# A change to a kernel

A Trainium2 kernel in raw Bass. Each change is traced through the code before it is run; then its result is given, and at the end why.

## The inputs

From the reference program:

~~~python
D_MODEL = 1024
BATCH = 1
SEQ = 512
DEPTH = 1
POOL_WINDOWS = (2, 4, 8, 16)
POOL_GROUPS = len(POOL_WINDOWS)
POOL_GROUP_W = 128
POOL_W = POOL_GROUPS * POOL_GROUP_W
N_HEADS = 8
HEAD_DIM = 64
N_KV_GROUPS = 2
HEADS_PER_GROUP = N_HEADS // N_KV_GROUPS
ATTN_W = N_HEADS * HEAD_DIM
KV_W = N_KV_GROUPS * HEAD_DIM
N_KV_SLOTS = 6
N_NSA_BRANCHES = 3
CMP_BLOCK = 32
CMP_STRIDE = 16
CMP_HIDDEN = 128
SEL_BLOCK = 64
N_SELECT = 16
WINDOW = 512
QUERY_CHUNK = 16
ROPE_THETA = 500000.0
ROT_DIM = HEAD_DIM // 4
N_MERGE = 2
D_FF = 2816
CONV_WIDTH = 3
IN_W = POOL_W + ATTN_W + N_KV_SLOTS * KV_W + N_HEADS * N_NSA_BRANCHES + N_MERGE * D_MODEL
RMS_EPS = 1e-6
NEG_INF = -1e30
SEL_FORCE = 1e9
DEPTH_2 = 2
MIX_WIDTH = D_MODEL
CONV_A_WIDTH = MIX_WIDTH // 4
DIFF_WIDTH = MIX_WIDTH // 2
CONF_WIDTH = MIX_WIDTH - CONV_A_WIDTH - DIFF_WIDTH
N_DIFF_HEADS = 4
DIFF_HEAD_DIM = DIFF_WIDTH // (2 * N_DIFF_HEADS)
DIFF_V_DIM = 2 * DIFF_HEAD_DIM
SHORT_CONV_K = 3
CONF_CONV_K = 31
def setup_inputs(seed=0):
    out = dict(first_inputs(seed))
    for name, value in second_inputs(seed + 1).items():
        if name != "x":
            out[name + "_2"] = value
    return out
def setup_inputs(seed=0):
    import zlib
    import numpy as np
    out = dict(_drawn_inputs(seed))
    spreads = {}
    factors = {'q_norm_g': 8.0,
     'k_norm_g': 8.0,
     'conv_b': 7.972,
     'glu_b_2': 8.0,
     'conf_dw_b_2': 4.279,
     'conf_ln_g_2': 21.213,
     'conf_ln_b_2': 22.175,
     'lam_k1_2': 5.535,
     'lam_k2_2': 8.0,
     'diff_subln_g_2': 5.237,
     'ffn_norm_g_2': 3.651,
     'final_norm_g_2': 7.992}
    for name, (base, spread) in spreads.items():
        noise = np.random.default_rng([zlib.crc32(name.encode()), seed]).standard_normal(out[name].shape)
        drawn = base * np.exp(spread * noise) if base else spread * noise
        out[name] = jnp.asarray(drawn.astype(out[name].dtype))
    for name, factor in factors.items():
        out[name] = (out[name] * factor).astype(out[name].dtype)
    return out
~~~

## The kernel

This version passes the check below. Parts that the changes do not touch are left out, as marked.

~~~python
from contextlib import ExitStack
from itertools import chain
import numpy as np
import concourse.bass as bass
from concourse import mybir
ALU = mybir.AluOpType
ACT = mybir.ActivationFunctionType
AX = mybir.AxisListType
F32 = mybir.dt.float32
F32R = mybir.dt.float32r
BF16 = mybir.dt.bfloat16
I32 = mybir.dt.int32
P = 128
S = 512
NT = S // P
# ... lines 16 to 48 left out
T_IN, N_IN = 15, 15
# ... lines 50 to 52 left out
T_MIX, N_MIX = 3 * KD, 4 * KD
T_OUT = KD
T_UP = 2 * KF
T_DOWN = DOWN_CHUNKS * KD
T_BLOCK1 = T_IN + T_MIX + T_OUT + T_UP + T_DOWN
# ... lines 58 to 62 left out
T_ALL = T_BLOCK1 + LAYERS * T_LAYER
# ... lines 64 to 76 left out
class Count:
    def __init__(self, const, terms=()):
        self.const, self.terms = const, tuple(terms)
    def __add__(self, n):
        return Count(self.const + n, self.terms)
    def loop(self, reg, step):
        return Count(self.const, self.terms + ((reg, step),))
    def half(self):
        assert all(s % 2 == 0 for _, s in self.terms)
        return Count(self.const // 2, [(r, s // 2) for r, s in self.terms])
    def even(self):
        assert all(s % 2 == 0 for _, s in self.terms)
        return self.const % 2
    def value(self, times=1):
        v = self.const * times
        for r, s in self.terms:
            v = r * (s * times) + v
        return v
    def low(self):
        return self.const
def qk_tile(n):
    return n - 4 if 4 <= n < 8 else n - 8 if 12 <= n < 16 else None
def layer_slots(n):
    for half in range(2):
        s = 2 * n + half
        yield s, [(h, s - HEAD_SLOT - 4 * h) for h in range(4) if 0 <= s - HEAD_SLOT - 4 * h <= 10]
def wait(eng, sem, count, times=1):
    if count.low() > 0:
        eng.wait_ge(sem, count.value(times))
def build(nc, x, positions, positions2, weights, par1, par2, consts, masks, masks2, w1, w2, pool_w, out):
    ctx = ExitStack()
# ... lines 108 to 118 stand in the diff
            return ctx.enter_context(nc.semaphore(name))
        xs = sb("xs", [P, KD, S])
        xh = sb("xh", [P, KD, S], F32R)
        xl = sb("xl", [P, KD, S], F32R)
# ... lines 123 to 125 left out
        cos = sb("cos", [P, S])
        sin = sb("sin", [P, S])
# ... lines 128 to 130 left out
        sqacc = sb("sqacc", [P, S])
        ybuf = sb("ybuf", [P, 2, S])
        BIG = top[0]
        UNIT = 4 * S
        assert BIG % UNIT == 0
        def big(name, unit, shape, dt=F32):
            size = int(np.prod(shape[1:])) * 4
            assert unit * UNIT + size <= 48 * UNIT, name
            return at(name, shape, dt, BIG + unit * UNIT)
        top[0] = BIG + 44 * UNIT
# ... lines 141 to 143 left out
        tmp2 = sb("tmp2", [P, 528])
        tmp3 = sb("tmp3", [P, 528])
        small2_at = top[0]
# ... lines 147 to 153 left out
        assert top[0] <= nc.sbuf_usable_end, (top[0], nc.sbuf_usable_end)
# ... lines 155 to 195 left out
        outs = at("outs", [P, 2, KD, HALF], F32, base + 4 * KD * S)
        lastx = at("lastx", [P, POOL_TILES, HALF], F32, base + 8 * KD * S)
# ... lines 198 to 201 left out
        kk = big("kk", 8, [P, 2, S])
        vt = big("vt", 10, [P, 2, NT, P])
        qall = big("qall", 12, [P, 4, S])
        cmp_p = big("cmp_p", 47, [P, 8, 32])
        cmp_pt = big("cmp_pt", 44, [64, S])
        cmsk = at("cmsk", [P, P + 256], BF16, BIG + 47 * UNIT + UNIT // 2)
        identb = cmsk[:, 0:P]
        identl = at("identl", [P, P], BF16, small2_at)[:, :]
# ... lines 210 to 214 left out
        cosp = big("cosp", 40, [P, 2, S])
# ... lines 216 to 220 left out
        pol = big("pol", 32, [P, 4, S], F32R)
        nh = big("nh", 36, [P, 4, S], F32R)
        nl = big("nl", 40, [P, 4, S], F32R)
        mh = big("mh", 0, [P, KD, S], F32R)
# ... lines 225 to 230 stand in the diff
        acp = big("acp", 7, [P, 2 + S])
        lv = big("lv", 9, [P, 4, NT, P])
        lq = big("lq", 13, [P, 2, S])
        lk = big("lk", 15, [P, 2, S])
# ... lines 235 to 256 left out
        ROT, POOLB, TR, STAT, BC, OUT = bank[2], bank[3], bank[4], bank[5], bank[6], bank[7]
# ... lines 258 to 261 left out
        HALF_OUT = [G[(N_BLOCK1 + LAYERS * N_LAYER - 1) % 2], TR]
        HALF_BC = [BC, OUT]
        NP = 2 * NU
        stored = sem("stored")
        raw_landed = [sem(f"raw_landed{i}") for i in range(2)]
# ... lines 267 to 272 stand in the diff
        turn1_landed = [sem(f"turn1_landed{i}") for i in range(2)]
        turn_landed = [sem(f"turn_landed{i}") for i in range(2)]
        hi_ready = sem("hi_ready")
        lo_ready = sem("lo_ready")
        chunk_done = sem("chunk_done")
        half_done = sem("half_done")
        tile_out = sem("tile_out")
        xh_ready = sem("xh_ready")
        xl_ready = sem("xl_ready")
        stat_ready = sem("stat_ready")
        root_ready = sem("root_ready")
        recip_ready = sem("recip_ready")
        bc_ready = sem("bc_ready")
        bc_read = sem("bc_read")
        sq_ready = sem("sq_ready")
        rot_in = sem("rot_in")
        rot_ready = sem("rot_ready")
        rot_read = sem("rot_read")
        vg_psum = sem("vg_psum")
        tr_read = sem("tr_read")
        sine_done = sem("sine_done")
        ready = {n: sem(n) for n in (
            "sq8_ready", "sq_summed", "tables", "blk_ready", "hid_psum", "hid_ready", "cmp_psum", "cmp_copied", "vct_psum", "vct_ready",
            "pool_in", "pool_psum", "pool_hi", "pool_lo",
            "s_psum", "max_ready", "exp_ready", "p_ready", "pt_psum", "pt_ready", "o_psum",
            "o_hi", "o_lo", "c_psum", "c_sub", "c_exp", "c_probs", "c_tpsum", "c_tready",
            "mix_sig", "mix_sum", "mix_hi", "mix_lo",
# ... lines 300 to 306 stand in the diff
            return slice(start, start + n) if isinstance(start, int) else bass.ds(start, n)
        def raw_slot(t):
            v = t.value()
            return raw[:, cols((v % 4) * (CB * P), CB * P)]
        t0 = Count(0)
        @block.sync
        def _(sp):
# ... lines 314 to 341 left out
            for c in range(2):
                sp.wait_ge(tile_out, c + 3)
                for g in range(2):
                    for half in range(2):
                        sp.dma_start(shifted[half * 64:(half + 1) * 64, c, g, :],
                                     kvraw[g * 64:(g + 1) * 64, c, 16 * half:16 * half + 16 * N_CMP])\
                            .then_inc(shift_landed, 16)
            def loads(start, end):
                trips = (end - start) // 4
                with sp.Fori(0, trips) as r:
                    for c in range(4):
                        slot, odd = (start + c) % 4, (start + c) % 2
                        t = Count(start + c).loop(r, 4)
                        chunk, landed, split = t.value(), t.half().value(16), (t + -3).value()
# ... lines 356 to 361 left out
                for t in range(start + 4 * trips, end):
                    load(t, t)
            def turn_halves(l, i):
                sp.wait_ge(R["rope_in"], 8 * l + i + 1)
                if i >= 2:
                    sp.wait_ge(rot_read, 7 + 8 * l + i - 1)
# ... lines 368 to 370 left out
            def turn_small(i):
                sp.wait_ge(rot_in, i + 1)
                if i >= 2:
                    sp.wait_ge(rot_read, i - 1)
# ... lines 375 to 387 left out
            for l in range(LAYERS):
                T = T_BLOCK1 + l * T_LAYER
# ... lines 390 to 404 left out
            for m in range(0, KD, 2):
                sp.wait_ge(R["out_ready"], m + 2)
                store(0, m)
            for m in (2, 4, 0, 6):
                if m < POOL_TILES:
                    sp.wait_ge(R["pool_out"], POOL_TILES)
                else:
                    sp.wait_ge(R["out_ready"], KD + m + 2 - POOL_TILES)
# ... lines 413 to 415 left out
        def _(pool):
            def rest(t):
                v = t.value()
                pool.wait_ge(hi_ready, (t + 1).value())
                part = CB * P // 4
                for h in range(4):
                    two = cols((v % 2) * (CB * P) + h * part, part)
                    x_ = pool.tensor_tensor(wl[:, :, :].rearrange("p s n -> p (s n)")[:, two],
                                            raw[:, cols((v % 4) * (CB * P) + h * part, part)],
                                            wh[:, :, :].rearrange("p s n -> p (s n)")[:, two].bitcast(F32),
                                            ALU.subtract)
                x_.then_inc(lo_ready, 1)
            def first_rest():
                part = CB * P // 4
                pool.wait_ge(R["first_hi"], 1)
                for h in range(4):
                    if h == 2:
                        pool.wait_ge(hi_ready, 1)
                    at_ = slice(h * part, (h + 1) * part)
                    x_ = pool.tensor_tensor(wl[:, 0, at_], raw[:, at_], wh[:, 0, at_].bitcast(F32), ALU.subtract)
                    if h == 1:
# ... lines 437 to 444 stand in the diff
                    if k == 0:
                        pool.tensor_scalar(conv[:, 1, :], cpad[:, 1, 0:S], c2("dw_w", TAPS), c2("dw_b", 1),
                                           ALU.mult, ALU.add)
                    else:
                        pool.drain()
                        pool.wait_ge(R["tap_prod"], Count(k).loop(l, TAPS - 1).value())
                        pool.tensor_tensor(conv[:, 1, :], conv[:, 1, :], tprod[:, k % 4, :], ALU.add)\
                            .then_inc(R["tap_added"], 1)
                done = 0
                for n in range(T_LIN):
                    if n == 6:
                        pool.wait_ge(R["glu_out"], Count(1).loop(l, 1).value())
                    rest(T + n)
# ... lines 458 to 461 left out
                with pool.Fori(T_LIN, T_LAYER) as t:
                    rest(T.loop(t, 1))
            pool.wait_ge(R["rstd_out"], 1)
            for m in range(POOL_TILES):
                pool.tensor_tensor(outs[:, 1, m, :], lastx[:, m, :], rstd[:, HALF:S], ALU.mult)\
                    .then_inc(R["pool_out"], 1)
        @block.tensor
        def _(pe):
# ... lines 470 to 527 left out
            def group(t, kh, kl, feed, feed_sem, hooks):
                for c in range(4):
                    s = (t + c).even()
                    pe.wait_ge(hi_ready, (t + (c + 1)).value())
                    for kk in range(2):
                        k = 2 * c + kk
                        pe.wait_ge(feed_sem, (feed + (k + 1)).value())
                        for a in range(4):
                            w = wh[:, s, (4 * kk + a) * P:(4 * kk + a + 1) * P]
# ... lines 537 to 541 left out
                    for kk in range(2):
                        for a in range(4):
                            i = mm(X4[a][:, :], wl[:, s, (4 * kk + a) * P:(4 * kk + a + 1) * P], kh(2 * c + kk),
                                   start=False, stop=c == 3 and kk == 1)
# ... lines 546 to 548 left out
            def first_group(hooks):
                def highs(c, kk):
                    k = 2 * c + kk
                    pe.wait_ge(xl_ready, k + 1)
                    for a in range(4):
                        w = wh[:, c % 2, (4 * kk + a) * P:(4 * kk + a + 1) * P]
                        mm(X4[a][:, :], w, xh[:, k, :], start=k == 0, stop=False)
                        mm(X4[a][:, :], w, xl[:, k, :], start=False, stop=False)
                def lows(c, kk):
                    for a in range(4):
                        x_ = mm(X4[a][:, :], wl[:, c % 2, (4 * kk + a) * P:(4 * kk + a + 1) * P],
                                xh[:, 2 * c + kk, :], start=False, stop=c == 3 and kk == 1)
                    return x_
                for c in range(4):
                    pe.wait_ge(*((hi_ready, c + 1) if c else (R["first_hi"], 1)))
# ... lines 564 to 569 left out
                    pe.wait_ge(*((lo_ready, c + 1) if c else (R["first_lo"], 1)))
# ... lines 571 to 606 left out
            def stats(u, src, cols_, n=P, per=1, tiles=NT, start=lambda i: True):
                for i in range(tiles):
                    lists = src(i)
                    for a, s_ in enumerate(lists):
# ... lines 611 to 618 left out
            def x_stats(u, feed):
                pe.wait_ge(xl_ready, (feed + KD).value())
                stats(u, lambda i: [sqacc[:, i * P:(i + 1) * P]], one)
# ... lines 622 to 639 left out
            def compress(c, half):
                if half == 0:
# ... lines 642 to 645 left out
                for l in range(8 * half, 8 * half + 8):
                    x_ = mm(POOLB[:, 0:2 * N_CMP], w1t[c][:, l, :],
                            blk[c][:, l, :, :].rearrange("p g n -> p (g n)"), start=l == 0, stop=l == 15)
                if half:
# ... lines 650 to 676 left out
            def first_stats():
                pe.wait_ge(par_landed, 16 * 2)
                pe.wait_ge(R["sq_summed"], 1)
                stats(Count(0), lambda i: [sqacc[:, i * P:(i + 1) * P]], one)
            pe.wait_ge(R["warm"], 1)
            for _ in range(WARM):
                mm(BC[:, 0:P], tmp2[:, 0:P], tmp2[:, P:2 * P], start=True, stop=True)
# ... lines 684 to 689 left out
            def vg_highs(c, i):
                for kk, k in enumerate(VG_BLOCKS[c]):
                    w = wh[:, (T_VG + c) % 2, kk * VG_COLS:(kk + 1) * VG_COLS]
                    mm(VG[i][:, 0:VG_COLS], xh[:, k, i * P:(i + 1) * P], w, start=k == 0, stop=False)
                    mm(VG[i][:, 0:VG_COLS], xl[:, k, i * P:(i + 1) * P], w, start=False, stop=False)
            def vg_lows(c, i):
                for kk, k in enumerate(VG_BLOCKS[c]):
                    x_ = mm(VG[i][:, 0:VG_COLS], xh[:, k, i * P:(i + 1) * P],
                            wl[:, (T_VG + c) % 2, kk * VG_COLS:(kk + 1) * VG_COLS], start=False, stop=k == KD - 1)
# ... lines 699 to 721 left out
            SB = [ROT, POOLB]
# ... lines 723 to 734 left out
                for _ in range(n):
                    next(filler)
            def score(p):
                j, b, i = p // 8, p // 4 % 2, p % 4
# ... lines 739 to 747 stand in the diff
                    pe.wait_ge(R["c_tready"], j)
                else:
                    pe.wait_ge(tr_read, 1)
                    pe.wait_ge(rot_read, 7)
                    pe.wait_ge(cmsk_landed, 16)
                mm(TR[:, 0:256], identb, cmp_mask, start=True, stop=False)
                for i in range(NT):
                    x_ = mm(TR[:, i * 64:(i + 1) * 64], qall[:, j, i * P:(i + 1) * P], kct, start=False,
# ... lines 756 to 815 left out
            def out_and_ffn(tb, nb, ysrc, y_ready, u, feed):
# ... lines 817 to 827 left out
                with pe.Fori(0, KF - 5) as r:
# ... lines 829 to 836 left out
            def down(tb, nb, h_lo, pairs_=KD // 2):
                with pe.Fori(0, pairs_) as r:
# ... lines 839 to 843 left out
            def last_down(tb, nb, h_lo):
# ... lines 845 to 851 left out
                def half_spread(h):
# ... lines 853 to 859 left out
                    if h == 1:
                        for i in range(2, 4):
                            x_ = pe.transpose(ROT[:, i * P:(i + 1) * P], s_recip[:, i:i + 1].to_broadcast([P, P]), ident)
                        x_.then_inc(R["pool_bc"], 1)
                def highs(c, h):
                    part = slice(HALF * h, HALF * (h + 1))
# ... lines 866 to 869 left out
                def lows(c, h):
                    part, blocks = slice(HALF * h, HALF * (h + 1)), min(CB, KF - CB * c)
# ... lines 872 to 881 left out
                for h in range(2):
                    for c in range(1, DOWN_CHUNKS):
# ... lines 884 to 887 left out
                        if h == 1 and c == 1:
                            pe.wait_ge(R["last_sum"], 1)
# ... lines 890 to 899 left out
                    if h == 0:
                        x_.then_inc(R["half_tile"], 1)
# ... lines 902 to 904 left out
                pe.wait_ge(R["last_sq"], 2)
# ... lines 906 to 913 left out
            for l in range(LAYERS):
# ... lines 915 to 978 left out
                def slot(n, half):
                    s, steps = list(layer_slots(n))[half]
# ... lines 981 to 998 left out
                vgroup(T + 8, N, {(c, half): lambda c=c, half=half: slot(8 + c, half)
                                  for c in range(4) for half in range(2)})
# ... lines 1001 to 1009 left out
        def _(act):
            def copy(o, i, scale=1.0):
                return act.activation(o, i, ACT.Copy, scale=scale)
            def head(t):
                s = t.even()
                act.wait_ge(raw_landed[s], (t.half() + 1).value(16))
                wait(act, chunk_done, t + -1)
                copy(wh[:, s, :], raw_slot(t)).then_inc(hi_ready, 1)
            def root(u, n, parts=P, scale=1.0, eps=EPS, plain=False, bias=None):
                act.wait_ge(stat_ready, (u + 1).value())
                wait(act, recip_ready, u)
                o, i = s_root[0:parts, 0:n], STAT[0:parts, 0:n]
                if plain:
                    copy(o, i, scale=scale).then_inc(root_ready, 1)
                else:
                    act.activation(o, i, ACT.Sqrt, scale=scale,
                                   bias=bias if bias is not None else eps_ap(eps)[0:parts, :])\
# ... lines 1027 to 1031 left out
            def feed(m, k, g, n):
                act.wait_ge(tile_out, (n + 1).value())
                wait(act, xl_ready, k + -1)
                if g is not None:
                    copy(flat(xh)[:, cols(m * S, S)], flat(xs)[:, cols(m * S, S)], scale=g)
                act.activation(sq[:, k.even(), :], flat(xs)[:, cols(m * S, S)], ACT.Square).then_inc(xh_ready, 1)
            def first_feed(i):
                act.wait_ge(x_landed[i], 16)
                for m in (2 * i, 2 * i + 1):
                    copy(xh[:, m, :], xs[:, m, :], scale=c1("mix_g", m)).then_inc(xh_ready, 1)
# ... lines 1042 to 1044 left out
            act.wait_ge(R["zeroed"], 1)
            copy(small[:, 190:191], small[:, 191:192])
            act.wait_ge(gains_landed, 16)
            act.wait_ge(x_landed[0], 16)
            copy(xh[:, 0, :], xs[:, 0, :], scale=c1("mix_g", 0)).then_inc(xh_ready, 1)
            act.wait_ge(raw_landed[0], 16)
            copy(wh[:, 0, 0:S], raw[:, 0:S]).then_inc(R["first_hi"], 1)
            copy(xh[:, 1, :], xs[:, 1, :], scale=c1("mix_g", 1)).then_inc(xh_ready, 1)
            copy(wh[:, 0, S:CB * P], raw[:, S:CB * P]).then_inc(hi_ready, 1)
# ... lines 1054 to 1064 left out
            def sine(i):
                o, a = ((sin, red), (cos, redb), (sin2, red2[0]), (cos2, red2[1]))[i]
                act.wait_ge(R["tables"], i + 1)
                act.activation(o[:, :], a[:, 0:S], ACT.Sin).then_inc(sine_done, 1)
            def pool_head(i):
                g = 3 - i
                act.wait_ge(R["pool_psum"], i + 1)
                copy(poh[:, g, :], MIXB[i][:, :], scale=c1("pool_scale", g)).then_inc(R["pool_hi"], 1)
            def vg_out(i, done, count, out_sem):
                act.wait_ge(done, count)
                copy(vt[:, :, i, :], VG[i][:, 0:2 * P].rearrange("p (b d) -> p b d", b=2), scale=row_rstd[:, i:i + 1])
# ... lines 1076 to 1080 left out
                    act.wait_ge(R["cmp_psum"], c)
                act.activation(hid, POOLB[:, 0:2 * N_CMP], ACT.Silu).then_inc(R["hid_ready"], 1)
            def tile_square(m, taken):
                act.wait_ge(tile_out, taken)
# ... lines 1085 to 1090 stand in the diff
            tile_square(3, 2)
            tile_root(2)
            act.wait_ge(chunk_done, 5)
            head(Count(6))
# ... lines 1095 to 1102 left out
            for n in range(6, N_IN):
                act.wait_ge(chunk_done, n + 1)
                head(Count(n + 2))
                if n < 9:
                    tile_root(n - 1)
                if n < 8:
# ... lines 1109 to 1114 stand in the diff
                    act.wait_ge(R["vct_psum"], 1)
                    copy(vct, BC[0:64, 0:P]).then_inc(R["vct_ready"], 1)
                    root(Count(7), 2, parts=32, scale=1.0 / 64)
                if n == 13:
# ... lines 1119 to 1121 left out
                if n == 13:
                    act.wait_ge(R["row_scale"], 1)
# ... lines 1124 to 1128 left out
            SB = [ROT, POOLB]
# ... lines 1130 to 1132 left out
            def exps(p):
                n = (p % 4 + 1) * P
                for g in range(2):
# ... lines 1136 to 1139 left out
                    act.activation(probs[:, e % 4, 0:n], SB[g][:, 0:n], ACT.Exp, scale=-1.0,
                                   bias=negmx[:, e % NU:e % NU + 1],
                                   accum_out=rows[:, e % NU:e % NU + 1]).then_inc(R["exp_ready"], 1)
            def puts(p):
                i = p % 4
                for g in range(2):
                    act.wait_ge(R["pt_psum"], 2 * p + g + 1)
                    copy(pt[:, g, 0:i + 1, i * P:(i + 1) * P],
                         TB[g][:, 0:(i + 1) * P].rearrange("p (c q) -> p c q", q=P)).then_inc(R["pt_ready"], 1)
            def out_head(j):
                act.wait_ge(R["o_psum"], j + 1)
                copy(nh[:, j, :], OUT[:, :]).then_inc(R["o_hi"], 1)
# ... lines 1152 to 1154 left out
            for p in range(NP):
# ... lines 1156 to 1159 left out
                    act.wait_ge(R["c_sub"], j + 1)
                    act.activation(cmp_p[:, :, :], cmp_p[:, :, :], ACT.Exp).then_inc(R["c_exp"], 1)
                if k == 4:
                    act.wait_ge(R["c_tpsum"], j + 1)
# ... lines 1164 to 1169 stand in the diff
                    out_head(j - 1)
                if k in (3, 6):
                    next_head(t + k // 3 - 1)
                if k in (4, 7):
# ... lines 1174 to 1181 left out
            for j in range(NT):
# ... lines 1183 to 1189 left out
                for c in range(2):
                    k = 2 * j + c
                    act.wait_ge(R["mix_sum"], k + 1)
                    copy(mh[:, k, :], (tmp2, tmp3)[c][:, 0:S], scale=0.5).then_inc(R["mix_hi"], 1)
            def out_and_ffn(t, n, u, feed0, gain, h0, first_block):
# ... lines 1195 to 1214 left out
                with act.Fori(3, KF) as r:
# ... lines 1216 to 1220 left out
            def hidden(n, k, j, first_block):
# ... lines 1222 to 1227 left out
                copy(flat(hh)[:, cols(j * S, S)], tmp[:, 1, :]).then_inc(R["h_hi"], 1)
            def down(t, n, feed0, gain):
                with act.Fori(0, KD // 2) as r:
# ... lines 1231 to 1237 left out
            def last_down(t, n, feed0):
                with act.Fori(0, KD // 2 - 1) as r:
# ... lines 1240 to 1252 left out
                for m in range(POOL_TILES):
                    copy(lastx[:, m, :], xs[:, m, HALF:S], scale=c2("next_g", m))
# ... lines 1255 to 1257 left out
                for h in range(2):
                    part = slice(HALF * h, HALF * (h + 1))
                    act.wait_ge(R["last_added"], h + 1)
                    act.activation(sq[:, (KD - 1) % 2, part], xs[:, KD - 1, part], ACT.Square).then_inc(R["last_sq"], 1)
# ... lines 1262 to 1264 left out
                act.wait_ge(R["pool_bc"], 1)
                copy(rstd[:, HALF:S], ROT[:, HALF:S]).then_inc(R["rstd_out"], 1)
# ... lines 1267 to 1272 left out
            for l in range(LAYERS):
                T = Count(T_BLOCK1).loop(l, T_LAYER)
# ... lines 1275 to 1277 left out
                act.wait_ge(R["par_ready"], L1.value())
# ... lines 1279 to 1292 left out
                def put(h, i):
                    act.wait_ge(R["pt_psum"], (TT + (4 * h + i + 1)).value())
                    copy(lpt[:, 0:i + 1, i * P:(i + 1) * P],
                         OUT[:, 0:(i + 1) * P].rearrange("p (c q) -> p c q", q=P)).then_inc(R["pt_ready"], 1)
                def y_head(name, src):
                    copy(yh[:, Y_ORDER.index(name), :], src).then_inc(R["y_hi"], 1)
# ... lines 1299 to 1328 left out
                for n in range(4, T_LIN):
                    for half, (s, steps) in enumerate(layer_slots(n)):
# ... lines 1331 to 1342 left out
                        if s == CONV_COPY:
                            act.wait_ge(R["conv_done"], L1.value())
                            copy(conv[:, 0, :], BC[:, :]).then_inc(R["conv_out"], 1)
# ... lines 1346 to 1361 left out
                    if i is not None:
                        if i >= 2:
                            act.wait_ge(turn_landed[i % 2], Count(64 * (i // 2)).loop(l, 256).value())
                        copy(ybuf[:, i % 2, :], G[(N + n).even()][:, :]).then_inc(R["rope_in"], 1)
# ... lines 1366 to 1380 left out
        def _(dve):
            tt, ts, stt = dve.tensor_tensor, dve.tensor_scalar, dve.scalar_tensor_tensor
            def fma(o, a, s, b):
                return stt(out=o, in0=a, scalar=s, in1=b, op0=ALU.mult, op1=ALU.add)
            def masked_peak(b, n, low):
                return dve.tensor_tensor_reduce(b[:, 0:n], b[:, 0:n], causal(n), -1.0, 3.0e38, ALU.add, ALU.min, low)
# ... lines 1387 to 1391 left out
            def feed(m, k, g):
                dve.wait_ge(xh_ready, (k + 1).value())
                if g is not None:
                    stt(out=tile_of(xl, m), in0=tile_of(xs, m), scalar=g, in1=tile_of(xh, m).bitcast(F32),
                        op0=ALU.mult, op1=ALU.subtract)
                tt(sqacc[:, :], sqacc[:, :], sq[:, k.even(), :], ALU.add).then_inc(xl_ready, 1)
            def recips(u, n, parts=P, plain=False):
                dve.wait_ge(root_ready, (u + 1).value())
                o, i = s_recip[0:parts, 0:n], s_root[0:parts, 0:n]
                (dve.tensor_copy(o, i) if plain else dve.reciprocal(o, i)).then_inc(recip_ready, 1)
            def pair_recips(u, n, parts=P):
                dve.wait_ge(root_ready, (u + 1).value())
                dve.reciprocal(s_recip[0:parts, 0:n], s_root[0:parts, 0:n])
                dve.drain()
                dve.tensor_copy(pairs[0:parts, 0:64 * n].rearrange("p (u d) -> p u d", d=64),
                                s_recip[0:parts, 0:n].unsqueeze(2).to_broadcast([parts, n, 64])).then_inc(recip_ready, 1)
            def x_norm(u):
# ... lines 1409 to 1411 left out
                dve.memset(sqacc[:, :], 0.0)
# ... lines 1413 to 1419 left out
            def table_steps(src, pf, an, tu, rds, inv):
# ... lines 1421 to 1431 left out
                for c in range(2):
                    rd = rds[c]
                    dve.drain()
                    ts(tu[:, :], an[:, :], 1.0 / two_pi, 0.25 * c, ALU.mult, ALU.add)
                    yield
                    dve.drain()
                    ts(tu[:, :], tu[:, :], magic, magic, ALU.add, ALU.subtract)
# ... lines 1439 to 1449 left out
                    ts(rd, rd, float(np.pi / 2) * c, lim, ALU.add, ALU.min)
# ... lines 1451 to 1454 left out
            dve.memset(tmp2[:, :], 0.0).then_inc(R["warm"], 1)
            dve.memset(small[:, :], 0.0)
            dve.memset(small2[:, :], 0.0)
            dve.memset(sqacc[:, :], 0.0)
# ... lines 1459 to 1462 left out
            dve.sem_inc(R["zeroed"], 1)
            dve.memset(turned1[:, :, :], 0.0)
            dve.wait_ge(gains_landed, 16)
            for m in range(KD):
# ... lines 1467 to 1469 left out
                stt(out=xl[:, m, :], in0=xs[:, m, :], scalar=c1("mix_g", m), in1=xh[:, m, :].bitcast(F32),
                    op0=ALU.mult, op1=ALU.subtract).then_inc(xl_ready, 1)
                for i in {3: (1,), 5: (2, 3), 7: (4, 5, 6, 7)}.get(m, ()):
                    dve.wait_ge(R["sq8_ready"], i + 1)
                    dve.drain()
                    x_ = tt(sqacc[:, :], sq8[:, 0, :] if i == 1 else sqacc[:, :], sq8[:, i, :], ALU.add)
# ... lines 1476 to 1485 left out
            def cosine(n):
                i = n - 2
                tt(cosp[:, i % 2, :], tmp[:, i % 2, :], cos[:, :], ALU.mult)
            def rotated(i):
# ... lines 1490 to 1496 stand in the diff
                g = 3 - i
                w = 2 << g
                y = ybuf[:, (8 + i) % 2, :]
                dve.memset(tmp2[:, 0:16], 0.0)
                dve.memset(tmp3[:, 0:16], 0.0)
                dve.tensor_copy(tmp2[:, 16:528], y)
                a, b, w_ = tmp2, tmp3, 1
                while w_ < w:
                    dve.drain()
                    tt(b[:, 16:528], a[:, 16:528], a[:, 16 - w_:528 - w_], ALU.add)
# ... lines 1507 to 1510 left out
                stt(out=tmp[:, i % 2, :], in0=a[:, 16:528], scalar=1.0 / w, in1=y, op0=ALU.mult, op1=ALU.subtract)
                tt(small2[:, 480:496], a[:, 16:32], cst[:, C["rcount"] + 16 * g:C["rcount"] + 16 * g + 16], ALU.mult)
                dve.drain()
                tt(tmp[:, i % 2, 0:16], small2[:, 480:496], y[:, 0:16], ALU.subtract).then_inc(R["pool_in"], 1)
            def pool_rest(i):
                g = 3 - i
                dve.wait_ge(R["pool_hi"], i + 1)
                stt(out=pol[:, g, :], in0=MIXB[i][:, :], scalar=c1("pool_scale", g), in1=poh[:, g, :].bitcast(F32),
                    op0=ALU.mult, op1=ALU.subtract).then_inc(R["pool_lo"], 1)
            def blocks(c, pe_name, g):
                e = pr1[:, P1[pe_name]:P1[pe_name] + 16].unsqueeze(2).to_broadcast([P, 16, N_CMP])
                x_ = tt(blk[c][:, :, g, :], shifted[:, c, g, :].rearrange("p (b l) -> p l b", l=16), e, ALU.add)
                if g:
                    x_.then_inc(R["blk_ready"], 1)
            def key_norm():
# ... lines 1526 to 1528 left out
                tt(ctm[:, 0:31], cyn[:, 0:31], ends(cos), ALU.mult).then_inc(rot_in, 1)
            def ends(a):
                return a[:, 16:S].rearrange("p (b l) -> p b l", l=16)[:, :, 15]
            def key_end():
                dve.wait_ge(rot_ready, 1)
                tt(csq[:, 0:31], STAT[:, 64:95], ends(sin), ALU.mult)
                dve.drain()
                for g in range(2):
                    h = slice(g * 64, (g + 1) * 64)
                    x_ = tt(kct[h, g * 32:g * 32 + 31], csq[h, 0:31], ctm[h, 0:31], ALU.add)
                x_.then_inc(rot_read, 1)
            def copy_cmp(c):
                dve.wait_ge(R["cmp_psum"], c + 1)
                for g in range(2):
                    at_ = c * g * 32
                    x_ = dve.tensor_copy((kcf, vcf)[c][g * 64:(g + 1) * 64, at_:at_ + 31],
# ... lines 1545 to 1554 left out
            dve.tensor_copy(row_rstd, s_recip[:, 0:NT])
            ts(half_rstd, s_recip[:, 0:NT], 0.5, None, ALU.mult).then_inc(R["row_scale"], 1)
            steps(tables1, 2)
            dve.wait_ge(bc_ready, 1)
            dve.tensor_copy(rstd[:, :], BC[:, :]).then_inc(bc_read, 1)
# ... lines 1560 to 1566 stand in the diff
            scaled(2)
            tile_taken(4)
            steps(tables1, 4)
            pair_recips(Count(2), 8)
# ... lines 1571 to 1577 left out
            for n in range(6, N_IN):
# ... lines 1579 to 1599 left out
                if n == 12:
                    pair_recips(Count(7), 2, parts=32)
# ... lines 1602 to 1612 left out
            SB = [ROT, POOLB]
            tables2 = table_steps(posi2, posf2, ang2, turns2, red2, "inv2")
            def gated(t, n, m, sig, half, o):
# ... lines 1616 to 1618 left out
                else:
                    dve.wait_ge(half_done, half + 1)
                return stt(out=o, in0=ybuf[:, m, :], scalar=1.0, in1=G[(n + 2 + m) % 2][:, :],
                           op0=ALU.add, op1=ALU.mult).then_inc(tile_out, 1)
            def pool_gated(j, m):
                gated(T_IN + 3 * j, N_IN + 4 * j, m, 2 * j, j, pm[:, 2 * j + m, :])
            def cmp_peak(j):
# ... lines 1626 to 1631 left out
                tt(cmp_p[:, :, :], sc, mx8.unsqueeze(2).to_broadcast([P, 8, 32]), ALU.subtract)\
                    .then_inc(R["c_sub"], 1)
            def cmp_norm(j):
                dve.wait_ge(R["c_exp"], j + 1)
                dve.tensor_reduce(sum8, cmp_p[:, :, :], AX.X, ALU.add)
# ... lines 1637 to 1646 left out
            def top(p):
                n = (p % 4 + 1) * P
                for g in range(2):
                    e = 2 * p + g
                    dve.wait_ge(R["s_psum"], e + 1)
                    masked_peak(SB[g], n, negmx[:, e % NU:e % NU + 1]).then_inc(R["max_ready"], 1)
            def scale(p):
                j, b, i = p // 8, p // 4 % 2, p % 4
                n = (i + 1) * P
                for g in range(2):
# ... lines 1657 to 1659 left out
                    if e == 0:
                        ts(small2[:, 0:96], small2[:, 0:96], 0.5, 0.5, ALU.mult, ALU.add)
# ... lines 1662 to 1666 left out
            def out_rest(j):
                dve.wait_ge(R["o_hi"], j + 1)
                tt(nl[:, j, :], OUT[:, :], nh[:, j, :].bitcast(F32), ALU.subtract).then_inc(R["o_lo"], 1)
            for p in range(NP):
# ... lines 1671 to 1674 left out
                top(p)
# ... lines 1676 to 1684 left out
                    take(Count(t + k // 3 - 1), Count(n + k // 3 - 1), ybuf[:, k // 3 - 1, :])
                if k == 7:
                    pool_gated(j, 0)
                if j < 2 and k not in (0, 2):
# ... lines 1689 to 1694 stand in the diff
            assert next(tables2, None) is None
            for j in range(NT):
                t, n = T_IN + 12 + 3 * j, N_IN + 16 + 4 * j
                if j == 0:
# ... lines 1699 to 1701 left out
                for c in range(2):
                    gated(t, n, c, 8 + 2 * j, 4 + j, tmp[:, c, :])
                    dve.drain()
                    tt((tmp2, tmp3)[c][:, 0:S], tmp[:, c, :], pm[:, 2 * j + c, :], ALU.add).then_inc(R["mix_sum"], 1)
                for c in range(2):
                    k = 2 * j + c
                    dve.wait_ge(R["mix_hi"], k + 1)
                    stt(out=ml[:, k, :], in0=(tmp2, tmp3)[c][:, 0:S], scalar=0.5, in1=mh[:, k, :].bitcast(F32),
                        op0=ALU.mult, op1=ALU.subtract).then_inc(R["mix_lo"], 1)
            def add_to_x(t, n, m, bank_=None):
                dve.wait_ge(chunk_done, (t + 1).value())
                b = G[n.even()] if bank_ is None else bank_
                tt(tile_of(xs, m), tile_of(xs, m), b[:, :], ALU.add).then_inc(tile_out, 1)
            def out_and_ffn(t, n, u, feed0, gain, h0, first_block):
# ... lines 1716 to 1728 left out
                with dve.Fori(4, KF) as r:
                    hidden(t.loop(r, 2), n.loop(r, 2), h0.loop(r, 1), r, first_block)
                return t + T_UP, n + T_UP
            def hidden(t, n, k, j, first_block, banks=(None, None), back=0):
                if first_block:
                    take(t + back, n, tmp2[:, 2:2 + S], bank_=banks[0])
# ... lines 1735 to 1737 left out
                    if isinstance(j, int) and j == 0:
                        dve.memset(tmp2[:, 0:2], 0.0)
                    dve.drain()
                    ts(tmp3[:, 0:S], tmp2[:, 2:2 + S], w(2), b, ALU.mult, ALU.add)
                    dve.drain()
                    fma(tmp3[:, 0:S], tmp2[:, 1:1 + S], w(1), tmp3[:, 0:S])
                    dve.drain()
                    fma(tmp[:, 0, :], tmp2[:, 0:S], w(0), tmp3[:, 0:S]).then_inc(R["conv_ready"], 1)
# ... lines 1746 to 1752 left out
                tt(flat(hl)[:, cols(j * S, S)], tmp[:, 1, :], flat(hh)[:, cols(j * S, S)].bitcast(F32),
                   ALU.subtract).then_inc(R["h_lo"], 1)
            def down(t, n, feed0, gain):
                with dve.Fori(0, KD // 2) as r:
# ... lines 1757 to 1761 left out
            def last_down(t, n, feed0):
# ... lines 1763 to 1768 left out
                def add_half(h):
                    part = slice(HALF * h, HALF * (h + 1))
                    tt(xs[:, KD - 1, part], xs[:, KD - 1, part], HALF_OUT[h][:, 0:HALF], ALU.add).then_inc(R["last_added"], 1)
                def scaled(h, m):
                    part = slice(HALF * h, HALF * (h + 1))
                    mul3(outs[:, h, m, :], xs[:, m, part], c2("next_g", m), HALF_BC[h][:, part]).then_inc(R["out_ready"], 1)
# ... lines 1775 to 1777 left out
                dve.wait_ge(R["half_tile"], 1)
                add_half(0)
                dve.wait_ge(R["last_sq"], 1)
                tt(sqacc[:, 0:HALF], sqacc[:, 0:HALF], sq[:, (KD - 1) % 2, 0:HALF], ALU.add).then_inc(R["last_sum"], 1)
# ... lines 1782 to 1799 left out
            for l in range(LAYERS):
                T = Count(T_BLOCK1).loop(l, T_LAYER)
# ... lines 1802 to 1804 left out
                dve.tensor_copy(par[:, :], pr2[:, bass.ds(l * NP2, NP2)]).then_inc(R["par_ready"], 1)
# ... lines 1806 to 1815 left out
                dve.memset(sqacc[:, :], 0.0)
# ... lines 1817 to 1819 left out
                def rot_end(i):
                    dve.wait_ge(turn_landed[i % 2], Count(64 * (i // 2 + 1)).loop(l, 256).value())
                    if i % 2:
                        tt(tmp2[:, 0:S], turned[:, i % 2, :], sinr, ALU.mult).then_inc(rot_read, 1)
                    else:
                        mul3(tmp2[:, 0:S], turned[:, i % 2, :], 0.125, sinr).then_inc(rot_read, 1)
# ... lines 1826 to 1852 left out
                def combine(h, i):
# ... lines 1854 to 1856 left out
                    row = [rows2[:, 2 * (NT * (h % 2) + i) + m:2 * (NT * (h % 2) + i) + m + 1] for m in range(2)]
# ... lines 1858 to 1863 left out
                def y_rest(name, src):
                    k = Y_ORDER.index(name)
                    dve.wait_ge(R["y_hi"], Count(k + 1).loop(l, KD).value())
                    tt(yl[:, k, :], src, yh[:, k, :].bitcast(F32), ALU.subtract).then_inc(R["y_lo"], 1)
# ... lines 1868 to 1972 left out
def kernel(**inputs):
# ... lines 1974 to 1991 left out
    def pair(v):
# ... lines 1993 to 2002 left out
        for kk, k in enumerate(ks):
# ... lines 2004 to 2016 left out
    for l in range(LAYERS):
# ... lines 2018 to 2020 left out
        parts = [w[:, 2304:2816]]
# ... lines 2022 to 2048 left out
        def put2(name, v, at=0):
# ... lines 2050 to 2107 left out
~~~

## The check

Each version is built for the chip and then run in the instruction-level simulator with its race detector on. The run must end, and the outputs must be finite and agree with the reference within bounds. A version can fail by a data race, a semaphore race, a deadlock, NaN or inf, wrong values, a read of memory that it has not written, or a refusal by the build. The simulator fills memory that was never written with NaN and refuses most reads of bytes that still belong to an earlier tile.

## Change 1, to the kernel above

~~~diff
--- before.py
+++ after.py
@@ -108,11 +108,13 @@
     with ctx:
         base = -(-nc.sbuf_base // (4 * S)) * (4 * S)
         top = [base]
+        where = {}
         def at(name, shape, dt, offset):
             return nc.alloc_sbuf_tensor_at(name, list(shape), dt, offset=offset)
         def sb(name, shape, dt=F32):
             size = int(np.prod(shape[1:])) * (2 if dt == BF16 else 4)
             t = at(name, shape, dt, top[0])
+            where[name] = top[0]
             top[0] += -(-size // 64) * 64
             return t
         def sem(name):
@@ -225,6 +227,13 @@
         ml = big("ml", 8, [P, KD, S], F32R)
         hh = big("hh", 0, [P, KF, S], F32R)
         hl = big("hl", KF, [P, KF, S], F32R)
+        PART_OF = [kk[:, 0, :], qall[:, 0, :], kk[:, 1, :], qall[:, 1, :], qall[:, 2, :], qall[:, 3, :]]
+        def row(name, place):
+            return at(name, [P, S], F32R, place if place > 100 else BIG + place * UNIT)[:, :]
+        STACKED = [[row(f"stacked{i}{g}", place) for g, place in enumerate(pair)] for i, pair in enumerate((
+            (45, where["sqacc"]), (39, 43), (46, where["cos"]), (38, 41), (12, 13), (39, 43)))]
+        LOW_PART = [row(f"low_part{i}", place) for i, place in enumerate((8, 42, 9) + 3 * (where["sin"],))]
+        KEY_PART, QUERY_PART = (0, 2), (1, 3, 4, 5)
         cpad = big("cpad", 0, [P, 2, TAPS - 1 + S])
         conv = big("conv", 3, [P, 2, S])
         ya = big("ya", 5, [P, 2, S])
@@ -267,6 +276,7 @@
         x_landed = [sem(f"x_landed{i}") for i in range(4)]
         gains_landed = sem("gains_landed")
         par_landed = sem("par_landed")
+        part_landed = sem("part_landed")
         late_landed = sem("late_landed")
         cmsk_landed = sem("cmsk_landed")
         shift_landed = sem("shift_landed")
@@ -300,7 +310,7 @@
             "conv_ready", "silu_ready", "prod_ready", "h_hi", "h_lo",
             "glu_out", "tap_prod", "tap_added", "v_psum", "v_out", "v_rest", "rope_in", "lam_in", "lam_psum", "lam_exp", "lam_ready", "glu_sig", "conv_done", "conv_out",
             "qk_ready", "head_normed", "ya_ready", "ln_sub", "ln_sq", "ln_scaled", "yc_ready", "y_hi", "y_lo",
-            "zeroed", "warm", "first_hi", "first_lo", "row_scale", "half_tile", "last_added", "last_sq", "last_sum", "pool_bc", "rstd_out", "pool_out", "out_ready", "par_ready")}
+            "zeroed", "kq_ready", "part_hi", "part_lo", "warm", "first_hi", "first_lo", "row_scale", "half_tile", "last_added", "last_sq", "last_sum", "pool_bc", "rstd_out", "pool_out", "out_ready", "par_ready")}
         R = ready
         block = ctx.enter_context(nc.Block())
         def cols(start, n):
@@ -437,8 +447,24 @@
                         x_.then_inc(R["first_lo"], 1)
                 x_.then_inc(lo_ready, 1)
             first_rest()
-            with pool.Fori(1, T_BLOCK1) as t:
-                rest(Count(0).loop(t, 1))
+            def low_part(i):
+                pool.wait_ge(R["part_hi"], i + 1)
+                if i > 3:
+                    pool.wait_ge(part_landed, 32 * i)
+                pool.tensor_tensor(LOW_PART[i], PART_OF[i], STACKED[i][0].bitcast(F32), ALU.subtract)\
+                    .then_inc(R["part_lo"], 1)
+                pool.wait_ge(R["part_lo"], i + 1)
+                for half, dest in enumerate(STACKED[i]):
+                    own, other = slice(half * 64, half * 64 + 64), slice(64 - half * 64, 128 - half * 64)
+                    moved = dest if i in KEY_PART else LOW_PART[i]
+                    pool.dma_start(dest[other, :], moved[own, :]).then_inc(part_landed, 16)
+            at_ = 1
+            for end, parts in ((12, (0,)), (13, (1,)), (17, (2, 3)), (20, (4,)), (23, (5,)), (T_BLOCK1, ())):
+                with pool.Fori(at_, end) as t:
+                    rest(Count(0).loop(t, 1))
+                for i in parts:
+                    low_part(i)
+                at_ = end
             for l in range(LAYERS):
                 T = Count(T_BLOCK1).loop(l, T_LAYER)
                 def tap(k):
@@ -739,9 +765,14 @@
                 n = (i + 1) * P
                 if p:
                     pe.wait_ge(R["exp_ready"], 2 * p)
+                key, query = KEY_PART[b], QUERY_PART[j]
+                if p in (0, 4) or i == 0 and b == 0:
+                    pe.wait_ge(part_landed, 32 * (max(key, query) + 1))
+                for g in range(2):
+                    mm(SB[g][:, 0:n], STACKED[query][g][:, i * P:n], STACKED[key][g][:, 0:n], start=True, stop=False)
                 for g in range(2):
                     h = slice(g * 64, (g + 1) * 64)
-                    mm(SB[g][:, 0:n], qall[h, j, i * P:n], kk[h, b, 0:n], start=True, stop=True)\
+                    mm(SB[g][:, 0:n], STACKED[query][g][h, i * P:n], LOW_PART[key][h, 0:n], start=False, stop=True)\
                         .then_inc(R["s_psum"], 1)
             def cmp_scores(j):
                 if j:
@@ -1085,6 +1116,11 @@
                 act.activation(sq[:, m % 2, :], ybuf[:, m % 2, :], ACT.Square).then_inc(sq_ready, 1)
             def tile_root(m):
                 root(Count(m - 1), 8, scale=1.0 / 64)
+            def high_part(i):
+                act.wait_ge(R["kq_ready"], (1, 3, 2, 4, 5, 6)[i])
+                a, b = STACKED[i]
+                copy(a, PART_OF[i])
+                copy(b[64:128, :], PART_OF[i][64:128, :]).then_inc(R["part_hi"], 1)
             act.wait_ge(chunk_done, 4)
             head(Count(5))
             tile_square(2, 1)
@@ -1109,6 +1145,7 @@
                     tile_square(n, n + 1)
                 if n in (9, 10):
                     hidden_cmp(n - 9)
+                    high_part(n - 9)
                 if n == 11:
                     act.wait_ge(R["cmp_copied"], 1)
                     act.activation(csq, kcf, ACT.Square).then_inc(sq_ready, 1)
@@ -1164,6 +1201,16 @@
                     copy(cmp_pt[:, :], TR[0:64, :]).then_inc(R["c_tready"], 1)
                 if p >= 2:
                     puts(p - 2)
+                if p == 1:
+                    act.wait_ge(rot_read, 7)
+                    high_part(2)
+                if p == 2:
+                    high_part(3)
+                if p == 10:
+                    act.wait_ge(R["part_lo"], 4)
+                    high_part(4)
+                if p == 18:
+                    high_part(5)
                 if k == 0 and j:
                     next_head(t - 1)
                 if k == 2 and j:
@@ -1490,7 +1537,7 @@
                 dve.wait_ge(turn1_landed[i % 2], 64 * (i // 2 + 1))
                 tt(tmp2[:, 0:S], turned1[:, i % 2, :], sin[:, :], ALU.mult).then_inc(rot_read, 1)
                 dve.drain()
-                tt(dsts[i], tmp2[:, 0:S], cosp[:, i % 2, :], ALU.add)
+                tt(dsts[i], tmp2[:, 0:S], cosp[:, i % 2, :], ALU.add).then_inc(R["kq_ready"], 1)
             dsts = [kk[:, 0, :], kk[:, 1, :]] + [qall[:, c, :] for c in range(4)]
             gains = [c1("sel_g"), c1("win_g")] + [q_g8] * 4
             def pooled(i):
@@ -1560,7 +1607,6 @@
             dve.drain()
             for m in (2, 3, 0, 1):
                 take(Count(3), Count(m), kvraw[:, m, :] if m < 2 else ybuf[:, m % 2, :], bank_=X4[m])
-            dve.memset(sqacc[:, :], 0.0)
             steps(tables1, 2)
             pair_recips(Count(1), 8)
             steps(tables1, 1)
@@ -1689,6 +1735,7 @@
                     if p == 1:
                         dve.wait_ge(late_landed, 16 * 7)
                     steps(tables2, 2)
+            dve.memset(sqacc[:, :], 0.0)
             scale(NP - 1)
             pool_gated(NT - 1, 1)
             out_rest(NT - 1)
~~~

### Trace

1. The diff, hunk by hunk.
 - `where` records `sb` offsets.
 - Aliases `STACKED`, `LOW_PART` are laid over BIG units 8, 9, 12, 13, 38, 39, 41 to 43, 45, 46 and over `sqacc`, `cos`, `sin`.
 - New semaphores: `part_landed`, `kq_ready`, `part_hi`, `part_lo`.
 - Pool: `low_part(i)` is threaded between pieces of the `rest` loop, with two DMAs per part.
 - PE: `score` becomes a K=128 product plus a K=64 correction in `SB[g]`.
 - ACT: `high_part(i)` at n = 9, 10 and p = 1, 2, 10, 18.
 - DVE: `rotated` increments `kq_ready`; the `sqacc` memset moves behind the attention loop.

2. Arithmetic of the stack. `copy(a, PART_OF[i])` fills all of row 0; `copy(b[64:128, :], ...)` fills the upper half of row 1. For half 0, own is 0:64 and other is 64:128; for half 1 they swap. A key (`moved = dest`) becomes [hi; hi], a query (`LOW_PART`) becomes [hi; lo], with group 1 mirrored. K=128 gives qhi·khi + qlo·khi, and the second product on `h` gives qhi·klo. All halves are written before `part_landed` reaches its count. The values are right, and the omitted lo·lo term is small.

3. Operand legality. Both matmul operands are F32R and written under that type by ACT or Pool. Pool touches SBUF only. `SB[g]` starts once with `start=True` over columns 0:n, and the accumulating product covers the same columns. The two groups use different banks, so one start does not clear the other's bits. No `sb` allocation is added, so space does not grow.

4. In-place rows. `LOW_PART[0]` is unit 8, which is `kk[:, 0, :]`, its own source; `LOW_PART[2]` is unit 9, `kk[:, 1, :]`. ACT's reads end before `part_hi`, and Pool waits for it. Subtracting onto the same addresses reads each element before replacing it. For a key the DMA overwrites half of `STACKED[i][0]`, which the subtract read; `pool.wait_ge(R["part_lo"], i + 1)` stands between. This closes.

5. Does `high_part(3)` overwrite live `cosp`? Unit 41 is `cosp[:, 1, :]`, last read by the final add of `rotated(5)`, after the `rot_read` increment. That increment alone therefore does not cover it. At p = 2, however, ACT has printed work behind score maxima, and DVE's `top` follows the rotations on its strict FIFO queue. No failure is established.

6. Are `sin`, `cos` and `sqacc` free? `act.wait_ge(rot_read, 7)` precedes `high_part(2)`, so `cos` and `sin` have had their last rotation reads. `LOW_PART[3]`, `[4]` and `[5]` all sit on `sin`; for i = 4, `pool.wait_ge(part_landed, 128)` counts all four earlier parts, and for i = 5 it is 160. `sqacc` is key storage through p = 27. The moved memset comes after `top(31)`, which waited on scores issued behind those reads. Closed by the last `top`.

7. Unit reuse: `STACKED[4]` takes units 12 and 13, which are `qall[:, 0]` and `qall[:, 1]`. `act.wait_ge(R["part_lo"], 4)` covers Pool's reads. The compressed scores of j = 1 also read `qall[:, 1]`; the ACT line carrying the `c_sub` wait's condition is left out, so that order stays undecided. `STACKED[5]` reuses 39 and 43 at p = 18, after query 0 is finished. What stands at units 45 and 46 is partly left out.

8. Can Pool block the chain? Before `low_part(0)` it runs rests 1 to 11; rest 11 needs `hi_ready` 12, from `head(Count(n + 2))` at n = 9, ahead of `high_part(0)`. Before `low_part(1)` it runs rest 12, which the head at n = 10 feeds. Before parts 2 and 3 it runs rests to 16, fed by the head at n = 14. The printed order shows no cycle; the DVE schedule of `rotated` is left out.

9. Counts on `part_landed`: each part adds 32, as two DMAs of 16. Totals after parts 0 to 5 are 32, 64, 96, 128, 160, 192. PE's waits are at p = 0: 64; p = 4: key 2, query 1, so 96; p = 8: key 0, query 3, so 128; p = 16: 160; p = 24: 192.

10. Which increments can be in flight at each wait? At p = 0 the value 64 needs all of parts 0 and 1, provided part 2 has not been issued. Part 2 needs `part_hi` 3, from ACT at p = 1, downstream of the first scores if ACT's `exps` come first in its loop body. That wait looks sound.

11. At p = 4 the value is 96. Pool runs `low_part(2)` and `low_part(3)` consecutively, from the tuple `(17, (2, 3))`. In `low_part(3)` the guard is `if i > 3`, false for i = 3, so nothing waits for part 2's DMAs. The only gates are `part_hi` 4 and Pool's own `part_lo` 4.

12. Does anything hold part 3 until PE has passed 96? `high_part(3)` runs on ACT at p = 2. `score(4)` first waits `exp_ready` 8, which needs `exps(3)`. With `exps(p)` running once per trip, the increment of `part_hi` to 4 precedes it on ACT. So part 3's DMAs are released before PE can leave that wait, and no printed wait makes them follow PE's wait on 96.

13. What does the mixture permit? With parts 0 and 1 at 64, four DMAs may be outstanding, worth 64 more. The Trainium skill's page on DMA says two DMAs in flight that share a semaphore can fill one another's count, and that two DMAs through one engine or queue are not ordered in their writes. So 96 can be reached with 32 drawn partly from part 3 while a half of `STACKED[2]` is still in flight. PE would then read [hi; hi] rows of key 2 with a stale half. The common Pool queue gives no closing line.

14. The later waits: 128 is met only by all four parts, because `low_part(4)` itself waits 128 before issuing. 160 is protected likewise by the i > 3 guard, and 192 is the total of all six parts. The 96 wait is the single exposed one.

15. Weighing. The layout arithmetic and most reuse close. The fault met first is the wait at p = 4 on `part_landed` at 96, which parts 2 and 3 can both satisfy. It needs no unlucky value of the data, only that both parts' DMAs are outstanding, which no printed line prevents. The undecided spots in steps 7 and 8 rank below it. The forecast is a semaphore race on `part_landed`; the doubt is whether the detector orders DMAs of one Pool queue.

Verdict before the run: it fails with a semaphore race (chance of passing: 33 in 100).

### Result

The version failed with a semaphore race.

~~~text
SemaphoreRace: PE (I-2300) waits for semaphore $109 part_landed >= 96, which can be met by Pool (I-810) (incremented it to 80), Pool (I-811) (incremented it to 96) and also by Pool (I-815) (incremented it to 112), Pool (I-816) (incremented it to 128): on hardware the wait may pass after either.
~~~

## Trying a fix

Steps 11 to 13 found this fault. PE's I-2300 waits at 96; Pool's I-810 and I-811 are part 2, reaching 80 and 96, while I-815 and I-816 are part 3, reaching 112 and 128. A repair can hold part 3 for part 2's landing, which `if i > 3` omits.

~~~diff
--- before.py
+++ after.py
@@ -450,5 +450,5 @@
             def low_part(i):
                 pool.wait_ge(R["part_hi"], i + 1)
-                if i > 3:
+                if i > 1:
                     pool.wait_ge(part_landed, 32 * i)
                 pool.tensor_tensor(LOW_PART[i], PART_OF[i], STACKED[i][0].bitcast(F32), ALU.subtract)\
~~~

Pool now waits at 64 before part 2 and at 96 before part 3, so later increments follow those that PE's waits count. Each new wait needs only DMAs already issued, so no cycle appears. No space total changes. The risk is a hidden fault after p = 4, above all the undecided reuse of `qall[:, 1, :]` by `STACKED[4]` at p = 10, or the reuse of `cosp`. The closed count outweighs it. Chance of passing: 77 in 100.

The patched version passed the check.

The run confirms that no race is found once parts 2 and 3 are held; the patched version was not run on a chip. The patch cures the fault. The wait at 64 before part 2 was not tested alone, and no message called for it. Given up is the overlap of part 3's subtract and DMAs with part 2's landing. For parts 2 and 3 the wait could stand just before the `pool.dma_start` loop, leaving the subtract free. For parts 4 and 5 it can stay before the subtract, which overwrites the `sin` row that the previous part's DMAs read.

## Why change 1 failed

The deciding rule: for a wait for at least a count, an increment that is not counted is harmless if it is ordered after the wait or after the increments that are counted. Part 3's had neither order. The Trainium skill's DMA page says that two DMAs in flight can fill one another's count. Before the change `score` read `qall` and `kk` directly, with no part DMA to wait for. A chip can be harmed: the same page reports stale reads on trn2 from such sharing. No run here shows stale data.

The trace in hindsight. Steps 11 to 13 decided it. One sentence of step 2 proves false: "All halves are written before `part_landed` reaches its count" does not hold for part 2, as step 13 itself says. The closing doubt of step 15, whether one Pool queue orders its DMAs for the detector, is settled for their increments of `part_landed`: it does not. Step 10, step 12 and the order in step 5 rested partly on left-out ACT lines. The open places of steps 7 and 8 stand unchanged in the patched version, so the simulator met no fault there; that settles nothing about a chip.

To carry over. When several DMAs raise one semaphore and a consumer waits for a running total, check for each wait whether a DMA that it does not count can be issued both before the counted ones have landed and before that wait has passed. If so, hold the later DMA until either has happened, or give each in-flight transfer group its own semaphore.
